# A change to a kernel

A Trainium2 kernel in raw Bass. Each change is traced through the code before it is run; then its result is given, and at the end why.

## The inputs

From the reference program:

~~~python
D_MODEL = 1024
BATCH = 1
SEQ = 512
DEPTH = 1
D_CONV = D_MODEL
CONV_WIDTH = 3
HEAD_DIM = 64
N_HEADS = D_MODEL // HEAD_DIM
N_KV_HEADS = N_HEADS // 8
GROUP = N_HEADS // N_KV_HEADS
WINDOW = 128
BLOCK = 128
N_BUCKETS = 32
MAX_DISTANCE = 128
D_FF = 4 * D_MODEL
EPS = 1e-6
NEG_INF = -1e30
Q_COLS = N_HEADS * HEAD_DIM
KV_COLS = N_KV_HEADS * HEAD_DIM
IN_COLS = 3 * D_CONV + Q_COLS + 2 * KV_COLS + 2 * D_MODEL
SPLITS = (D_CONV, 2 * D_CONV, 3 * D_CONV,
          3 * D_CONV + Q_COLS,
          3 * D_CONV + Q_COLS + KV_COLS,
          3 * D_CONV + Q_COLS + 2 * KV_COLS,
          3 * D_CONV + Q_COLS + 2 * KV_COLS + D_MODEL)
kernel_name = "hybrid_conv_swa_gated_block"
_drawn_inputs = setup_inputs
def setup_inputs(seed: int = 0) -> dict:
    key = jax.random.key(seed)
    ks = jax.random.split(key, 14)
    f32 = jnp.float32
    nrm = lambda k, shape, scale: jax.random.normal(k, shape, f32) * scale
    return {
        "x": nrm(ks[0], (BATCH, SEQ, D_MODEL), 1.0),
        "attn_norm_g": 1.0 + nrm(ks[1], (DEPTH, D_MODEL), 0.05),
        "w_in": nrm(ks[2], (DEPTH, D_MODEL, IN_COLS), D_MODEL ** -0.5),
        "conv_w": nrm(ks[3], (DEPTH, CONV_WIDTH, D_CONV), CONV_WIDTH ** -0.5),
        "w_conv_out": nrm(ks[4], (DEPTH, D_CONV, D_MODEL), D_CONV ** -0.5),
        "attn_sinks": nrm(ks[5], (DEPTH, N_HEADS), 0.5),
        "rel_bias": nrm(ks[6], (N_BUCKETS, N_HEADS), 0.5),
        "w_attn_out": nrm(ks[7], (DEPTH, Q_COLS, D_MODEL), Q_COLS ** -0.5),
        "w_o": nrm(ks[8], (DEPTH, D_MODEL, D_MODEL), D_MODEL ** -0.5),
        "mlp_norm_g": 1.0 + nrm(ks[9], (DEPTH, D_MODEL), 0.05),
        "w_up": nrm(ks[10], (DEPTH, D_MODEL, D_FF), D_MODEL ** -0.5),
        "w_down": nrm(ks[11], (DEPTH, D_FF, D_MODEL), D_FF ** -0.5),
        "final_norm_g": 1.0 + nrm(ks[12], (D_MODEL,), 0.05),
    }
def setup_inputs(seed=0):
    import zlib
    import numpy as np
    out = dict(_drawn_inputs(seed))
    spreads = {}
    factors = {'attn_sinks': 8.0}
    for name, (base, spread) in spreads.items():
        noise = np.random.default_rng([zlib.crc32(name.encode()), seed]).standard_normal(out[name].shape)
        drawn = base * np.exp(spread * noise) if base else spread * noise
        out[name] = __import__('jax').numpy.asarray(drawn.astype(out[name].dtype))
    for name, factor in factors.items():
        out[name] = (out[name] * factor).astype(out[name].dtype)
    return out
~~~

## The kernel

This version passes the check below. Parts that the changes do not touch are left out, as marked.

~~~python
from contextlib import ExitStack
import numpy as np
import concourse.bass as bass
from concourse import mybir
F32 = mybir.dt.float32
F32R = mybir.dt.float32r
ALU = mybir.AluOpType
ACT = mybir.ActivationFunctionType
P = 128
D = 1024
T = 512
KT = D // P
TB = T // P
# ... lines 14 to 27 left out
STAGES = 13
# ... lines 29 to 76 left out
    before = [m for m in range(n) if slots[m] == slots[n]]
# ... lines 78 to 83 left out
    if s > AO:
        return 9 + 3 * (up_no(s) - 4) + k
    return 3 * s - max(s - 1, 0) + k - (1 if seeded(s) else 0)
def copied_no(s, k):
    return 3 * up_no(s) + k
def home_of(s, name):
    if s == GC:
        return {"B11": 6, "B12": 13, "T3": 13, "T2": 2, "B21": 1, "B22": 1, "T4": 3, "T1": 10}[name]
    if name == "T4":
        return 6 if s < WO else 14 if s == WO else (12, 6)[(s - WO) % 2]
    if s == GA and name == "T1":
        return 13
    turn = {"T3": 0, "B12": 0, "B21": 1, "T1": 2}
    if name in turn:
        return (3, 4, 5 if s == AO else 10)[(s + turn[name]) % 3] if s < WO else (9, 10, 11)[(s - 3 + turn[name]) % 3]
    return {"B11": 0, "B22": 1, "T2": 2}[name] if s < WO else {"B11": 7, "B22": 1, "T2": 8}[name]
def frees(engine, half, t):
    return sum(FREES[KINDS[x]][half] == engine for x in range(t + 1))
class Pass:
    def __init__(self, reg, first, end):
        self.reg, self.first, self.end = reg, first, end
def at(f, x, step, it):
    if isinstance(it, int):
        return f(x + step * it)
    v = [f(x + step * i) for i in range(it.first, it.end)]
    slope = v[1] - v[0]
    assert all(b - a == slope for a, b in zip(v, v[1:]))
    return it.reg * slope + (v[0] - slope * it.first)
def keys_of(n):
    return ((1,), P) if isinstance(n, int) and n == 0 else ((0, 1), 0)
def index(it):
    return it if isinstance(it, int) else it.reg
def first_of(it):
    return it if isinstance(it, int) else it.first
def build(nc, x, attn_norm_g, w_in, conv_w, w_conv_out, attn_sinks, rel_bias, w_attn_out, w_o,
          mlp_norm_g, w_up, w_down, final_norm_g, out):
    ctx = ExitStack()
    with ctx:
        base = -(-nc.sbuf_base // 64) * 64
        top = [base]
        def place(name, shape, dt=F32, offset=None):
            size = 4 * int(np.prod(shape[1:]))
            if offset is None:
                offset = top[0]
                top[0] = -(-(offset + size) // 64) * 64
            return nc.alloc_sbuf_tensor_at(name, shape, dt, offset=offset)
        ring_at = top[0]
        raw = [place(f"raw{i}", [P, 1024]) for i in range(4)]
        wgt = [place(f"wgt{i}", [P, 2, 2048], F32R) for i in range(3)]
        h_at = top[0]
        h = place("h", [P, 2, KT, T], F32R)
        gates = place("gates", [P, 2, KT, T], offset=h_at)
        qa_at = top[0]
        qa = place("qa", [P, KT, T])
        y = place("y", [P, KT, T])
        one_at = top[0]
        bias = place("bias", [P, HEADS, 2 * P])
        qs = place("qs", [P, KT, 2, P], F32R)
        khi = place("khi", [P, KV, T], F32R)
        vnat = place("vnat", [P, TB, KV * HD])
        xn = place("xn", [P, TB, D], offset=one_at)
        mixed = place("mixed", [P, KT, T], offset=one_at)
        hid = place("hid", [P, KT, T], offset=one_at)
        res = place("res", [P, TB, D], offset=one_at + 4 * KT * T)
        top[0] = max(top[0], one_at + 4 * 2 * KT * T)
        two_at = top[0]
        klo = place("klo", [P, KV, T], F32R)
        pr = place("pr", [P, 2, 4, 2 * P])
        pt = place("pt", [P, 2, 2, 4 * P], F32R)
        vs = place("vs", [P, 2, KV, 2, HD], F32R)
        pv_low = place("pv_low", [HD, T])
        slot_at = [two_at + 2 * KT * T * i for i in range(3)] + [one_at + 6 * KT * T, two_at + 6 * KT * T]
        s_hi_tile = [place(f"s_hi_tile{i}", [P, 4, 2 * P], F32R, offset=o) for i, o in enumerate(slot_at)]
        s_lo_tile = [place(f"s_lo_tile{i}", [P, 4, 2 * P], F32R, offset=o + 2 * 4 * 4 * P) for i, o in enumerate(slot_at)]
        top[0] = max(top[0], two_at + 4 * 2 * KT * T)
        top[0] = max(top[0], two_at + 4 * 2 * KT * T)
        ta_at = top[0]
        ta = place("ta", [P, 2, T])
        tz_at = top[0]
        tz = place("tz", [P, 2, T + 2])
# ... lines 164 to 169 stand in the diff
        gfin = place("gfin", [P, D], offset=ty_at)
        BUF = 4 * 2048
        ring = [ring_at + BUF * i for i in range(8)]
        one, two = ([o + BUF * i for i in range(4)] for o in (one_at, two_at))
        home_at = [ring[7], ring[3], ring[1], ring[6], one[2], one[3], ring[4],
                   ring[1], qa_at + BUF, qa_at, ring[2], ring[7], ring[6], two[3], qa_at + 2 * BUF]
        high_at = [ring[5], ring[0]]
        home_raw = [place(f"home_raw{i}", [P, 2048], offset=o) for i, o in enumerate(home_at)]
        home_lo = [place(f"home_lo{i}", [P, 2048], F32R, offset=o) for i, o in enumerate(home_at)]
        high = [place(f"high{i}", [P, 2048], F32R, offset=o) for i, o in enumerate(high_at)]
        h2_at = [h_at, h_at + BUF, qa_at + 2 * BUF, qa_at + 3 * BUF, h_at + 2 * BUF, two[3], h_at + 3 * BUF]
        h2_hi = [place(f"h2_hi{i}", [P, 4, 2 * P], F32R, offset=o) for i, o in enumerate(h2_at)]
        h2_lo = [place(f"h2_lo{i}", [P, 4, 2 * P], F32R, offset=o + BUF // 2) for i, o in enumerate(h2_at)]
        h2_sum = [place(f"h2_sum{i}", [P, 4, 2 * P], offset=o + BUF // 2) for i, o in enumerate(h2_at)]
        h2_a11, h2_a12, h2_a21, h2_a22 = (place(n, [P, 4, 2 * P], offset=o) for n, o in (
            ("h2_a11", h2_at[M5]), ("h2_a12", h2_at[M3]), ("h2_a21", h2_at[M7]), ("h2_a22", h2_at[N4] + BUF // 2)))
        hs_at = [qa_at + 2 * BUF, qa_at + 3 * BUF, two[3], two_at + 4 * KV * T + 4 * 8 * 2 * P]
        hs_hi = [place(f"hs_hi{i}", [P, 4, 2 * P], F32R, offset=o) for i, o in enumerate(hs_at)]
        hs_lo = [place(f"hs_lo{i}", [P, 4, 2 * P], F32R, offset=o + BUF // 2) for i, o in enumerate(hs_at)]
        hs_sum = [place(f"hs_sum{i}", [P, 4, 2 * P], offset=two[2] + BUF // 2 if i == 1 else o + BUF // 2)
                  for i, o in enumerate(hs_at)]
        hs_part = place("hs_part", [P, 4, 2 * P], offset=hs_at[0])
        pr_at = two_at + 4 * KV * T
        q_at = {M1: ring[4], N2: ring[5], M6: pr_at, M5: one_at + BUF, M7: one[2], M3: ring[1], N4: pr_at}
        ql_at = {**q_at, M1: ring[0], N2: one_at, M6: ring[0]}
        q_raw = {i: place(f"q_raw{i}", [P, 2048], offset=o) for i, o in q_at.items() if i != N4}
        q_raw[N4] = q_raw[M6]
        q_lo = {i: place(f"q_lo{i}", [P, 2048], F32R, offset=o) for i, o in ql_at.items()}
        q_hi = [place(f"q_hi{i}", [P, 2048], F32R, offset=ring[6 + i]) for i in range(2)]
        g_hi, g_lo = (place(n, [P, 4, 2 * P], F32R, offset=one[3] + o) for n, o in (("g_hi", 0), ("g_lo", BUF // 2)))
        ident = place("ident", [P, P])
        pcol = place("pcol", [P, 5 * KT])
        rbt = place("rbt", [HEADS, BUCKETS])
        rrow_at = top[0]
        prow = place("prow", [5 * KT, P])
        ext = place("ext", [HEADS, 3 * P])
        rrow = place("rrow", [P, T], offset=rrow_at)
        vdif = place("vdif", [P, TB - 1, KV * HD], offset=rrow_at)
        sink = place("sink", [P, HEADS])
        eps = place("eps", [P, 1])
        ssq = place("ssq", [P, TB])
        rms = place("rms", [P, 2, TB])
        ss2 = place("ss2", [P, 3, TB])
        rr2 = place("rr2", [P, 2, TB])
        ss3 = place("ss3", [P, 2, TB])
        rms3 = place("rms3", [P, 3, TB])
        top_m = place("top_m", [P, 2, 4])
        neg_m = place("neg_m", [P, 2, 4])
        snk_d = place("snk_d", [P, 2, 4])
        den = place("den", [P, 2, 4])
        tot = place("tot", [P, 2, 4])
        rec = place("rec", [P, 2, 4])
        g1, g2 = 0, KT
        bias_rows = nc.dram_tensor("bias_rows", (HEADS, 3 * P), F32)
        h_sums = nc.dram_tensor("h_sums", (4, 2, P, 8 * P), F32)
        pair = [ctx.enter_context(nc.psum_tensor(f"pair{i}", [P, 2, T], F32)) for i in range(4)]
        bank = [pair[i // 2][:, i % 2, :] for i in range(8)]
        def region(s, i):
            chain, n2 = ((0, 1), (3, 0), (1, 3), (0, 1))[s] if s < WO else (0, 1) if is_up(s) else (1, 3)
            other = 3 if s == WO else 2
            return {N2: 2 if s == WO else n2, M5: other, M3: other}.get(i, chain)
        B_SC, B_PT, B_PV, B_VT = 2, 4, 6, 3
        B_KV, B_TILE = 2, 2
        Q_REGION = {N2: 0, M5: 2, M3: 2}
        def sem(name):
            return ctx.enter_context(nc.semaphore(name))
        x_in = [sem(f"x_in{b}") for b in range(TB)]
        raw_in = [sem(f"raw_in{i}") for i in range(4)]
        rows_in, table_in, bias_out, bias_in, out_done = (
            sem(n) for n in ("rows_in", "table_in", "bias_out", "bias_in", "out_done"))
        res_in = [sem(f"res_in{i}") for i in range(2)]
        hi_ready, lo_ready = sem("hi_ready"), sem("lo_ready")
        half_ready = [sem(f"half_ready{j}") for j in range(2)]
        free_act = [sem(f"free_act{j}") for j in range(2)]
        free_dve = [sem(f"free_dve{j}") for j in range(2)]
        ident_step, zeroed, ext_step = sem("ident_step"), sem("zeroed"), sem("ext_step")
        par_t, par_ready = sem("par_t"), sem("par_ready")
        sq_done, rms_step, xn_ready, xt_ready = sem("sq_done"), sem("rms_step"), sem("xn_ready"), sem("xt_ready")
        h_hi, h_ready = sem("h_hi"), sem("h_ready")
        wide = sem("wide")
# ... lines 250 to 359 left out
        def _(sp):
# ... lines 361 to 375 left out
            def load_x(b):
                sp.dma_start(xn[:, b, :], x[b * P:(b + 1) * P, :]).then_inc(x_in[b], 16)
# ... lines 378 to 481 left out
        def _(pool):
            g = nc.gpsimd
            g.memset(ident[:, :], 0.0).then_inc(ident_step, 1)
            g.memset(eps[:, :], EPS).then_inc(ident_step, 1)
            pool.wait_ge(ident_step, 2)
            g.affine_select(out=ident[:, :], in_=ident[:, :], compare_op=ALU.not_equal, fill=1.0, base=0,
                            pattern=[[-1, P]], channel_multiplier=1).then_inc(ident_step, 1)
# ... lines 489 to 549 left out
                mask(TB - 1, qd)
            for s in range(GA, STAGES):
                add_t3(s)
                if s == WO:
                    pool.wait_ge(s_lo, part_no(AO, M7) + 1)
                else:
                    wait_used(pool, s - 1, M1 if s == AO else M7)
                t1_first(s)
                t1_second(s)
            def gain(b):
                pool.wait_ge(ss3_ready, b + 1)
                ch = early(b)
                r = res[:, b, 512 * ch:512 * ch + 512]
                g.tensor_tensor(r, r, gfin[:, 512 * ch:512 * ch + 512], ALU.mult).then_inc(gained, 1)
            pool.wait_ge(gfin_in, 16)
            gain(0)
            gain(1)
        N_ZEROED = 1
        @block.tensor
        def _(pe):
            mm = nc.tensor.matmul
            def transposed_strip(s, step, it, t, tstep, rhs, hooks={}):
                first = first_of(it)
                w = wgt[weight_slot(s + step * first)][:, :, :].rearrange("p c (k n) -> p c k n", k=KT)
                quarters = [(j, e) for j in range(2) for e in range(2)]
                for q, (j, e) in enumerate(quarters):
                    if e == 0 and t + tstep * first > 0:
                        who = FREES[KINDS[t - 1 + tstep * first]][j]
                        wait(pe, (free_act if who == "A" else free_dve)[j],
                             at(lambda v: frees(who, j, v), t - 1, tstep, it))
                    if j == 0:
                        wait(pe, lo_ready, at(lambda v: 2 * v + e + 1, s, step, it))
                    for k in range(4 * e, 4 * e + 4):
                        half = cols(j * P, P)
                        wh, wl = w[:, 0, k, half], w[:, 1, k, half]
                        mm(bank[j][:, :], wh, rhs[:, 0, k, :], start=(k == 0), stop=False)
                        mm(bank[j][:, :], wh, rhs[:, 1, k, :], start=False, stop=False)
                        last = mm(bank[j][:, :], wl, rhs[:, 0, k, :], start=False, stop=(k == KT - 1))
                    if e == 1:
                        last.then_inc(half_ready[j], 1)
                    for f in hooks.get(q, ()):
                        f()
            def scores(n, qd):
                if qd == 0:
                    pe.wait_ge(free_dve[1], 1)
                    wait(pe, qs_ready, 2 * n + 2)
                wait(pe, logits, 4 * n + qd)
                kbs, lo = keys_of(n)
                keys = cols((n + kbs[0] - 1) * P, len(kbs) * P)
                for i in range(4):
                    head = 4 * qd + i
                    acc = bank[B_SC + i // 2][:, 256 * (i % 2) + lo:256 * (i % 2) + 256]
                    q = qs[:, head // 2, head % 2, :]
                    kg = head // (HEADS // KV)
                    mm(acc, q, khi[:, kg, keys], start=True, stop=False)
                    last = mm(acc, q, klo[:, kg, keys], start=False, stop=True)
                last.then_inc(qk_ready, 1)
            def transpose_probs(n, qd):
                wait(pe, p_ready, 4 * n + (qd + 1))
                wait(pe, pt_ready, 4 * n + qd)
                for i in range(4):
                    c = 2 * (i % 2) + i // 2
                    last = nc.tensor.transpose(bank[B_PT][:, c * P:(c + 1) * P], pr[:, qd % 2, i, P:2 * P], ident[:, :])
                last.then_inc(t_ready, 1)
            def values(n, qd):
                wait(pe, pt_ready, 4 * n + (qd + 1))
                if qd == 0:
                    wait(pe, vs_ready, n + 1)
                wait(pe, pv_out, 4 * n + qd)
                kg = qd // 2
                steps = [(kb, part) for kb in reversed(keys_of(n)[0]) for part in range(2)]
                for e, (kb, part) in enumerate(steps):
                    if e == 2:
                        wait(pe, pt_masked, 8 * n + (2 * qd - 6))
                    last = mm(bank[B_PV][:, :], vs[:, kb, kg, :, :].rearrange("p a d -> p (a d)"), pt[:, part, kb, :],
                              start=(e == 0), stop=(e == len(steps) - 1))
                last.then_inc(pv_ready, 1)
            def tile_place(k):
                return bank[B_TILE + k % 4][:, 2 * P * (k // 4):2 * P * (k // 4) + 2 * P]
            def x_transposes(b):
# ... lines 630 to 637 stand in the diff
                for _ in range(n):
# ... lines 639 to 647 stand in the diff
                at_ = Q_ORDER.index(i)
                whi, wlo = (t[:, :].rearrange("p (k n) -> p k n", k=4) for t in (q_hi[at_ % 2], q_lo[i]))
                if i in HS:
                    ahi, alo = hs_hi[HS.index(i)][:, :, :], hs_lo[HS.index(i)][:, :, :]
                else:
                    ahi, alo = (four_of(h[:, part, :, :], *{M1: (0, 0), N2: (0, 1), N4: (1, 1)}[i]) for part in range(2))
                acc = four(Q_REGION.get(i, 3))
                for kind in range(3):
                    w, a_ = ((whi, ahi), (whi, alo), (wlo, ahi))[kind]
                    early_ = i in (M1, N2)
                    if early_ and kind < 2:
                        order = [(k, f) for k in range(4) for f in range(4)]
                    elif early_:
                        order = [(k, f) for e in range(2) for f in range(4) for k in (2 * e, 2 * e + 1)]
                    else:
                        by_k = i == M6 and kind == 0
                        order = [(k, f) for k in range(4) for f in range(4)] if by_k else \
                            [(k, f) for f in range(4) for k in range(4)]
                        if kind == 0:
                            pe.wait_ge(q_high, 5 if i == M6 else at_ + 4)
                        elif kind == 2:
                            pe.wait_ge(q_low, at_ + 3)
                        if i in HS:
                            if kind == 0:
                                pe.wait_ge(hs_split, H_HIGHS[i] + 1)
                            elif kind == 1:
                                pe.wait_ge(hs_ready, H_SUMS[i] + 1)
                    seen = 0
                    for k, f in order:
                        if i == M6 and kind == 0 and (k, f) == (2, 0):
                            pe.wait_ge(q_high, 6)
                        if early_ and k + 1 > seen:
                            seen = k + 1
                            if kind == 0:
                                pe.wait_ge(h_hi, 4 * at_ + k + 1)
                                if k % 2 == 0:
                                    pe.wait_ge(q_high, 2 * at_ + k // 2 + 1)
                            elif kind == 1:
                                pe.wait_ge(h_ready, 4 * at_ + k + 1)
                            elif k % 2 == 0:
                                pe.wait_ge(q_low, 2 * at_ + k // 2 + 1)
                        last = mm(acc[:, f, :], w[:, k, f * P:(f + 1) * P], a_[:, k, :],
                                  start=(i in (M1, N2, M5) and kind == 0 and k == 0 and f % 2 == 0),
                                  stop=(kind == 2 and k == 3), skip_group_check=True)
                        if kind == 2 and k == 3 and f % 2 == 1:
                            last.then_inc(q_prod, 1)
                    if kind in between:
                        between[kind]()
            def late_transposes():
                pe.wait_ge(h_ready, 8)
                x_transposes(2)
                x_transposes(3)
            def kv_strip():
                w = wgt[weight_slot(S_KV)][:, :, :].rearrange("p c (k n) -> p c k n", k=KT)
                for j in range(2):
                    if j:
                        pe.wait_ge(wide, 4)
                    for at_, k in enumerate(KV_ORDER):
                        if j == 0:
                            pe.wait_ge(lo_ready, k // 4 + 1)
                            pe.wait_ge(h_ready, 8 + max(LATE_TILES.index(k), 1) + 1)
                        half = cols((1 - j) * P, P)
                        wh, wl = w[:, 0, k, half], w[:, 1, k, half]
                        first, end = at_ == 0, at_ == KT - 1
                        acc = bank[B_KV + j][:, :]
                        mm(acc, wh, h[:, 0, k, :], start=first, stop=False)
                        mm(acc, wh, h[:, 1, k, :], start=False, stop=False)
                        last = mm(acc, wl, h[:, 0, k, :], start=False, stop=end)
                    last.then_inc(half_ready[j], 1)
            q_product(M1)
            q_product(N2, {0: late_transposes})
            kv_strip()
            pe.wait_ge(q_c11_base, 1)
            def value_transposes():
                pe.wait_ge(free_act[0], 1)
                pe.wait_ge(free_dve[1], 1)
                for b in range(TB):
                    last = nc.tensor.transpose(bank[B_VT][:, b * P:(b + 1) * P], ty[:, 1, b * P:(b + 1) * P],
                                               ident[:, :])
                last.then_inc(vt_done, 1)
# ... lines 728 to 757 left out
            def residual_transposes(i, j, r):
                for k in range(4):
                    for b in range(2):
                        last = nc.tensor.transpose(four(r)[:, k, b * P:(b + 1) * P],
                                                   res[:, 2 * i + b, 512 * j + k * P:512 * j + (k + 1) * P], ident[:, :])
                last.then_inc(rt_ready, 1)
            def mixed_transposes(at_, r):
# ... lines 765 to 767 left out
                for k in range(4):
                    for b in range(2):
                        c = P * (k % 2)
                        last = nc.tensor.transpose(four(r)[:, k, b * P:(b + 1) * P],
                                                   four_of(mixed, i, j)[:, 2 * b + k // 2, c:c + P], ident[:, :])
                last.then_inc(mix_t, 1)
            def row_transposes():
                pe.wait_ge(rbc_ready, 1)
                pe.wait_ge(h2_raw, 12)
                for b in range(TB):
                    last = nc.tensor.transpose(bank[7][:, b * P:(b + 1) * P], rbc[:, b, :], ident[:, :])
                last.then_inc(rrow_t, 1)
# ... lines 780 to 784 left out
            def up_product(s, i, fresh, between=None):
# ... lines 786 to 788 left out
                for kind in range(3):
# ... lines 790 to 799 left out
                    for f in range(4):
                        for k in range(4):
                            last = mm(acc[:, f, :], w[:, k, f * P:(f + 1) * P], a_[:, k, :],
                                      start=(fresh and kind == 0 and k == 0 and f % 2 == 0),
                                      stop=(kind == 2 and k == 3), skip_group_check=True)
                        if kind == 2 and f % 2 == 1:
                            last.then_inc(prod, 1)
                    if between and kind == between[0]:
                        between[1]()
            def product(s, i, fresh, between={}):
# ... lines 810 to 819 left out
                for at_, (b, kind) in enumerate(order):
# ... lines 821 to 839 left out
                    for k in range(4):
                        last = mm(pair[region(s, i)][:, b, :], a_[:, k, b * P:(b + 1) * P], w[:, k, :],
                                  start=(fresh and kind == 0 and k == 0), stop=(kind == 2 and k == 3),
                                  skip_group_check=True)
                    if kind == 2:
                        last.then_inc(prod, 1)
# ... lines 846 to 938 left out
        def _(act):
# ... lines 940 to 957 left out
            act.wait_ge(ident_step, 2)
            a(rms[:, 0, 0:1], eps[:, :], ACT.Sqrt)
            def root(b):
                act.wait_ge(x_in[b], 16)
                a(ta[:, :, :].rearrange("p a n -> p (a n)"), xn[:, b, :], ACT.Square,
                  accum_out=ssq[:, b:b + 1]).then_inc(sq_done, 1)
                act.wait_ge(sq_done, b + 1)
                a(rms[:, 0, b:b + 1], ssq[:, b:b + 1], ACT.Sqrt, bias=eps[:, :], scale=1.0 / D).then_inc(root_done, 1)
# ... lines 966 to 1058 left out
            def stage_values(n):
# ... lines 1060 to 1062 left out
                for kb in keys_of(n)[0]:
                    last = a(vs[:, kb, :, 0, :], block_values(n, kb), ACT.Copy)
                last.then_inc(vs_hi, 1)
# ... lines 1066 to 1333 left out
                    a(rr2[:, 0, :], ss2[:, 2, :], ACT.Sqrt, bias=eps[:, :], scale=1.0 / D).then_inc(rr2_step, 1)
                if first:
                    h2_high(M7)
                else:
                    square(s, 0)
                high_part(s, M7)
                copy_out(s, zc12, M6, -1.0)
                if first:
                    act.wait_ge(rrow_t, 1)
                    a(rrow[:, :], bank[7], ACT.Copy).then_inc(rrow_ready, 1)
                    h2_high(M3)
                    h2_high(N4)
                    square(s, 0)
                s_high(s + 1, M1)
                high_part(s, M3)
                copy_out(s, zc22, M5)
                high_part(s, N4)
                square(s, 1)
                high_part(s + 1, M1)
                square(s, 2)
                s_high(s + 1, N2)
                high_part(s + 1, N2)
                square(s, 3)
                high_part(s + 1, M6)
                s_high(s + 1, M6)
                high_part(s + 1, M5)
                s_high(s + 1, M5)
                high_part(s + 1, M7)
                s_high(s + 1, M7)
                high_part(s + 1, M3)
                s_high(s + 1, M3)
                if s + 2 >= STAGES:
                    act.wait_ge(s_lo, part_no(STAGES - 1, M5) + 1)
                    for b in range(2):
                        early_squares(b)
                high_part(s + 1, N4)
                s_high(s + 1, N4)
                if s + 2 < STAGES:
                    high_part(s + 2, M1)
            for b in range(2, TB):
                early_squares(b)
            act.wait_ge(ss3_ready, TB)
            a(rms3[:, 0, :], ss3[:, 0, :], ACT.Identity, bias=eps[:, :], scale=1.0 / D).then_inc(root3_part, 1)
            act.wait_ge(root3_part, 1)
            def root_of(b):
                act.wait_ge(drained, drained_before(STAGES - 1) + 6 + b)
                act.wait_ge(ss3_ready, TB + b)
                sum_squares(b, 1 - early(b), 1)
                act.wait_ge(ss3_ready, TB + b + 1)
                a(rms3[:, 1, b:b + 1], ss3[:, 1, b:b + 1], ACT.Sqrt, bias=rms3[:, 0, b:b + 1],
                  scale=1.0 / D).then_inc(root3_done, 1)
            def scale_early(b):
                if b < 2:
                    act.wait_ge(gained, b + 1)
                else:
                    act.wait_ge(gained_late, b - 1)
                act.wait_ge(fin_step, b + 1)
                ch = early(b)
                a(res[:, b, 512 * ch:512 * ch + 512], res[:, b, 512 * ch:512 * ch + 512], ACT.Copy,
                  scale=rms3[:, 2, b:b + 1]).then_inc(out_early[b], 1)
            root_of(0)
            root_of(1)
            scale_early(0)
            root_of(2)
            scale_early(1)
            root_of(3)
            scale_early(3)
            act.wait_ge(out_early[3], 1)
            act.dma_start(out[rows_of(3), 512:D], res[:, 3, 512:D]).then_inc(out_done, 16)
        @block.vector
        def _(dve):
            v = nc.vector
            def lo_chunks(s, step=0, it=0, chunks=(0, 1)):
                s1 = s + step * first_of(it)
                for e in chunks:
                    wait(dve, hi_ready, at(lambda w: 2 * w + e + 1, s, step, it))
                    w = wgt[weight_slot(s1)]
                    v.tensor_tensor(w[:, 1, 1024 * e:1024 * e + 1024], raw[raw_slot(2 * s1 + e)][:, :],
                                    f32(w[:, 0, 1024 * e:1024 * e + 1024]), ALU.subtract).then_inc(lo_ready, 1)
            def scale_x(b):
# ... lines 1414 to 1420 stand in the diff
                v.tensor_tensor(q_lo[i][:, c], q_raw[i][:, c], f32(q_hi[at_ % 2][:, c]), ALU.subtract).then_inc(q_low, 1)
            def q_low_part(i):
                at_ = Q_ORDER.index(i)
                dve.wait_ge(q_high, at_ + 4)
                if i == M6:
                    dve.wait_ge(q_prod, 2)
                v.tensor_tensor(q_lo[i][:, :], q_raw[i][:, :], f32(q_hi[at_ % 2][:, :]), ALU.subtract).then_inc(q_low, 1)
            def tile_of(k):
                return bank[B_TILE + k % 4][:, 2 * P * (k // 4):2 * P * (k // 4) + 2 * P]
            def tile_high(k):
                dve.wait_ge(xt_ready, k + 1)
                v.tensor_scalar(h[:, 0, k, 0:2 * P], tile_of(k), pcol[:, g1 + k:g1 + k + 1], None, ALU.mult
                                ).then_inc(h_hi, 1)
            def tile_low(half, at_, k):
                if half:
                    dve.wait_ge(h_hi, 8 + 2 * (at_ // 2) + 2)
                    if at_ < 2:
                        dve.wait_ge(wide, 2)
                else:
                    dve.wait_ge(h_hi, at_ + 1)
                t = cols(2 * P * half, 2 * P)
                v.scalar_tensor_tensor(out=h[:, 1, k, t], in0=tile_of(k), scalar=pcol[:, g1 + k:g1 + k + 1],
                                       in1=f32(h[:, 0, k, t]), op0=ALU.mult, op1=ALU.subtract).then_inc(h_ready, 1)
# ... lines 1444 to 1453 stand in the diff
            for k in range(4):
                tile_low(0, k, k)
            q_low_half(M1, 0)
            q_low_half(M1, 1)
            scale_x(2)
            for k in range(4, 8):
                tile_low(0, k, k)
            scale_x(3)
            q_low_half(N2, 0)
            q_low_half(N2, 1)
            late_low(0)
            lo_chunks(S_KV, chunks=(0,))
            late_low(1)
            lo_chunks(S_KV, chunks=(1,))
            late_low(2)
            late_low(3)
            def h_part(part, i, j):
                return f32(four_of(h[:, part, :, :], i, j))
            def step_done(n):
                dve.wait_ge(hs_step, n)
            def h_s3():
                dve.wait_ge(wide, 8)
                v.tensor_tensor(hs_part[:, :, :], h_part(0, 0, 0), four_of(qa, 1, 0), ALU.subtract).then_inc(hs_step, 1)
                step_done(1)
                v.tensor_tensor(hs_sum[0][:, :, :], hs_part[:, :, :], h_part(1, 0, 0), ALU.add).then_inc(hs_step, 1)
            def h_s2():
                step_done(2)
                v.scalar_tensor_tensor(out=hs_sum[1][:, :, :], in0=four_of(qa, 1, 1), scalar=-1.0, in1=hs_sum[0][:, :, :],
                                       op0=ALU.mult, op1=ALU.subtract).then_inc(hs_step, 1)
            def h_s1():
                step_done(3)
                v.tensor_tensor(hs_sum[2][:, :, :], h_part(0, 0, 0), hs_sum[1][:, :, :], ALU.add).then_inc(hs_step, 1)
                step_done(4)
                v.tensor_tensor(hs_sum[2][:, :, :], hs_sum[2][:, :, :], h_part(1, 0, 0), ALU.add).then_inc(hs_step, 1)
            def h_s4():
                step_done(3)
                v.tensor_tensor(hs_sum[3][:, :, :], h_part(0, 0, 1), hs_sum[1][:, :, :], ALU.add).then_inc(hs_step, 1)
                step_done(6)
                v.tensor_tensor(hs_sum[3][:, :, :], hs_sum[3][:, :, :], h_part(1, 0, 1), ALU.add).then_inc(hs_step, 1)
            def sum_low(i):
                dve.wait_ge(hs_split, H_HIGHS[i] + 1)
                k = HS.index(i)
                v.tensor_tensor(hs_lo[k][:, :, :], hs_sum[k][:, :, :], f32(hs_hi[k][:, :, :]), ALU.subtract
                                ).then_inc(hs_ready, 1)
            def q_sum_t2():
                dve.wait_ge(q_t3_in, 16)
                for e in range(2):
                    c = cols(1024 * e, 1024)
                    v.tensor_tensor(q_raw[M6][:, c], q_raw[M1][:, c], q_raw[M7][:, c], ALU.add).then_inc(q_t2, 1)
            def q_add(i, j, of, base, done, op):
                dve.wait_ge(base, 1)
                dve.wait_ge(q_prod, 2 * Q_ORDER.index(of) + 2)
                c = four_of(qa, i, j)
                v.tensor_tensor(c, c, four(Q_REGION.get(of, 3)), op).then_inc(done, 1)
            h_s3()
            h_s2()
            q_sum_t2()
            sum_low(M6)
            h_s1()
            q_low_part(M6)
            sum_low(M5)
            q_add(0, 0, N2, q_c11_base, q_c11, ALU.add)
            q_low_part(M5)
            sum_low(M7)
            q_low_part(M7)
            h_s4()
            for kg in range(KV):
                src = slice(HD * kg, HD * kg + HD)
                dve.wait_ge(k_hi, 2 * kg + 2)
                for up in range(2):
                    i = v.scalar_tensor_tensor(out=klo[HD * up:HD * up + HD, kg, :], in0=bank[B_KV + 1][src, :],
                                               scalar=SCALE, in1=f32(khi[src, kg, :]), op0=ALU.mult,
                                               op1=ALU.subtract)
            i.then_inc(free_dve[1], 1)
            sum_low(M3)
            q_low_part(M3)
            q_add(1, 1, M7, q_c22_base, q_c22, ALU.subtract)
            dve.wait_ge(vt_done, 1)
            v.tensor_copy(vnat[:, :, :], bank[B_VT][:, :].rearrange("p (b n) -> p b n", b=TB)).then_inc(v_ready, 1)
            q_low_part(N4)
# ... lines 1534 to 1546 left out
            def add_bias(n, qd):
# ... lines 1548 to 1558 left out
                v.tensor_scalar(neg_m[:, qd % 2, :], top_m[:, qd % 2, :], -1.0, None, ALU.mult)
# ... lines 1560 to 1564 left out
            def normalise(n, qd):
# ... lines 1566 to 1571 left out
                for i in range(4):
                    w = pr[:, s, i, P:2 * P]
                    i_ = v.tensor_scalar(w, w, rec[:, s, i:i + 1], None, ALU.mult)
# ... lines 1575 to 1585 left out
            def conv(n, it, j):
                dve.wait_ge(half_ready[j], at(lambda w: w + 1, S_MIX + 1, 3, it))
                dve.wait_ge(free_act[j], at(lambda w: frees("A", j, w), S_MIX, 3, it))
                v.tensor_tensor(tz[:, j, 2:T + 2], bank[j][:, :], ta[:, j, :], ALU.mult).then_inc(free_dve[j], 1)
# ... lines 1590 to 1592 left out
                v.tensor_scalar(ty[:, j, :], tz[:, j, 2:T + 2], tap(2), None, ALU.mult).then_inc(conv1, 1)
                for i in (1, 0):
                    dve.wait_ge(conv1, n * 6 + (3 * j + 2 - i))
                    v.scalar_tensor_tensor(out=ty[:, j, :], in0=tz[:, j, i:T + i], scalar=tap(i), in1=ty[:, j, :],
                                           op0=ALU.mult, op1=ALU.add).then_inc(conv1, 1)
            def conv_gate(n, it, j):
                dve.wait_ge(half_ready[j], at(lambda w: w + 1, S_MIX + 2, 3, it))
                wait(dve, conv1, n * 6 + (3 * j + 3))
                v.tensor_tensor(y[:, cols(n * 2 + j, 1), :], bank[j][:, :].rearrange("p (a n) -> p a n", a=1),
                                ty[:, j:j + 1, :], ALU.mult).then_inc(free_dve[j], 1)
# ... lines 1603 to 1694 left out
            def s2(s):
# ... lines 1696 to 1700 left out
                v.scalar_tensor_tensor(out=sum_of(s, 2)[:, :, :], in0=a_part(s, 1, 1), scalar=-1.0, in1=a_part(s, 1, 0),
                                       op0=ALU.mult, op1=ALU.subtract).then_inc(sums(s), 1)
# ... lines 1703 to 1733 left out
            def h2_s3_s2():
# ... lines 1735 to 1737 left out
                v.scalar_tensor_tensor(out=h2_sum[M6][:, :, :], in0=h2_a22[:, :, :], scalar=-1.0, in1=h2_sum[M7][:, :, :],
                                       op0=ALU.mult, op1=ALU.subtract).then_inc(h2_sums, 1)
# ... lines 1740 to 1773 left out
            def gate_conv(at_):
# ... lines 1775 to 1777 left out
                v.tensor_tensor(u, u, src[:, :, :], ALU.mult).then_inc(gated, 1)
            def gate_attn(at_):
# ... lines 1780 to 1782 left out
                v.tensor_tensor(u, u, src[:, :, :], ALU.mult).then_inc(weighed, 1)
# ... lines 1784 to 1788 left out
            def relu(s, at_):
# ... lines 1790 to 1796 left out
                v.scalar_tensor_tensor(out=z[:, :, :], in0=src[:, :, :], scalar=0.0, in1=factors, op0=ALU.max,
                                       op1=ALU.mult).then_inc(relu_done, 1)
# ... lines 1799 to 1936 left out
            def gain(b):
# ... lines 1938 to 1940 left out
                v.tensor_tensor(r, r, gfin[:, 512 * ch:512 * ch + 512], ALU.mult).then_inc(gained_late, 1)
            def scale_late(b):
# ... lines 1943 to 1945 left out
                v.scalar_tensor_tensor(out=r, in0=r, scalar=rms3[:, 2, b:b + 1], in1=gfin[:, 512 * ch:512 * ch + 512],
                                       op0=ALU.mult, op1=ALU.mult).then_inc(out_late, 1)
            for s in range(WO + 1, STAGES, 2):
                last = s + 2 > STAGES - 1
# ... lines 1950 to 1979 left out
                if last:
                    drain(s + 1, 1, 0, 0, N2, ALU.add)
                more = 1 if last else 0
# ... lines 1983 to 1992 left out
                if last:
# ... lines 1994 to 1996 left out
                if last:
# ... lines 1998 to 2015 left out
            v.tensor_scalar(res[:, 2, 512:D], res[:, 2, 512:D], rms3[:, 2, 2:3], None, ALU.mult).then_inc(out_early[2], 1)
# ... lines 2017 to 2035 left out
~~~

## The check

Each version is built for the chip and then run in the instruction-level simulator with its race detector on. The run must end, and the outputs must be finite and agree with the reference within bounds. A version can fail by a data race, a semaphore race, a deadlock, NaN or inf, wrong values, a read of memory that it has not written, or a refusal by the build. The simulator fills memory that was never written with NaN and refuses most reads of bytes that still belong to an earlier tile.

## Change 1, to the kernel above

~~~diff
--- before.py
+++ after.py
@@ -164,6 +164,7 @@
         ty_at = top[0]
         ty = place("ty", [P, 2, T])
         rbc = place("rbc", [P, TB, P], offset=ty_at + 4 * T)
+        diag = place("diag", [P, TB, P], offset=ty_at)
         zc11, zc12, zc22 = (place(n, [P, 4, 2 * P], offset=o) for n, o in
                             (("zc11", ta_at), ("zc12", tz_at), ("zc22", ty_at)))
         m2_sum, m1_sum = (place(n, [P, 4, 2 * P], offset=o) for n, o in (("m2_sum", ta_at), ("m1_sum", tz_at)))
@@ -630,8 +631,8 @@
                 pe.wait_ge(xn_ready, b + 1)
                 for n in range(4):
                     for k in (n, n + 4):
-                        last = nc.tensor.transpose(tile_place(k)[:, P * (b % 2):P * (b % 2) + P],
-                                                   xn[:, b, k * P:(k + 1) * P], ident[:, :])
+                        last = mm(tile_place(k)[:, P * (b % 2):P * (b % 2) + P], xn[:, b, k * P:(k + 1) * P],
+                                  diag[:, b, :], start=True, stop=True)
                     if b % 2:
                         last.then_inc(xt_ready, 1)
             def idle_transposes(n):
@@ -639,9 +640,9 @@
                     nc.tensor.transpose(bank[KT - 2][:, 3 * P:T], ident[:, :], ident[:, :])
             pe.wait_ge(ident_step, 3)
             idle_transposes(28)
-            x_transposes(0)
             pe.wait_ge(rows_in, 16 * 3)
             nc.tensor.transpose(bank[KT - 1][:, T - 5 * KT:T], prow[:, :], ident[0:5 * KT, 0:5 * KT]).then_inc(par_t, 1)
+            x_transposes(0)
             x_transposes(1)
             idle_transposes(4)
             def q_product(i, between={}):
@@ -1414,7 +1415,7 @@
                 dve.wait_ge(root_done, b + 1)
                 v.reciprocal(rms[:, 1, b:b + 1], rms[:, 0, b:b + 1]).then_inc(rms_step, 1)
                 dve.wait_ge(rms_step, b + 1)
-                v.tensor_scalar(xn[:, b, :], xn[:, b, :], rms[:, 1, b:b + 1], None, ALU.mult).then_inc(xn_ready, 1)
+                v.tensor_scalar(diag[:, b, :], ident[:, :], rms[:, 1, b:b + 1], None, ALU.mult).then_inc(xn_ready, 1)
             def q_low_half(i, e):
                 at_, c = Q_ORDER.index(i), cols(1024 * e, 1024)
                 dve.wait_ge(q_high, 2 * at_ + e + 1)
@@ -1444,10 +1445,11 @@
             def late_low(n):
                 for at_ in (2 * n, 2 * n + 1):
                     tile_low(1, at_, LATE_TILES[at_])
+            dve.wait_ge(ident_step, 3)
             scale_x(0)
-            scale_x(1)
             dve.wait_ge(par_t, 1)
             v.tensor_copy(pcol[:, :], bank[KT - 1][:, T - 5 * KT:T]).then_inc(par_ready, 1)
+            scale_x(1)
             dve.wait_ge(par_ready, 1)
             for k in range(4):
                 tile_high(k)
~~~

### Trace

1. Hunks in order.
 - New `diag` `[P, TB, P]` at `ty_at`.
 - `x_transposes(b)`: eight transposes of `xn` become matmuls against `diag[:, b, :]`.
 - PE order: the `prow` transpose into `bank[7]` and its `rows_in` wait move before `x_transposes(0)`.
 - `scale_x(b)`: DVE writes `diag[:, b, :]` from `ident`, no longer `xn` in place; `xn_ready` still increments.
 - DVE start: new `ident_step >= 3` wait; the `pcol` copy moves before `scale_x(1)`.

2. Does `diag` overlap anything live? It spans 4·128·4 = 2048 bytes, `ty_at` to `ty_at+2048`, exactly `ty[:, 0, :]`. `rbc` starts at `ty_at + 4 * T` = +2048, so it is disjoint. `value_transposes` reads `ty[:, 1, ...]`, also in the upper half. `zc22` and `gfin` cover it, but serve later stages. `top[0]` is not moved, so space does not grow.

3. Can a printed writer of `ty[:, 0]` reach `diag` while PE reads it? The last read is block 3 in `late_transposes`, called inside `q_product(N2, {0: late_transposes})`, before `kv_strip`. `conv` first writes `ty[:, 0, :]` after waiting on `half_ready[0]` for a later strip and on `conv`'s product. PE completes matmuls in program order, so that increment follows every `diag` read. Some `ty` users are in left-out lines, but the visible phase split leaves the lower half unused until `conv`.

4. Is the formula right? Matmul computes `lhsT.T @ rhs`. With `lhsT = xn[:, b, k*P:(k+1)*P]` (token, feature) and a diagonal `rhs`, element (feature d, token t) is x[t,d]·rms[t]. `ident` row t times `rms[:, 1, b]` puts rms[t] on the diagonal, so the result equals the old scaled transpose. Both operands are F32, 128 rows and 128 moving columns, in SBUF, with fp32 output of 512 bytes inside one bank. Other products are zeros times finite x. Rounding stays at fp32 level; plain F32 operands are not the F32R type of the split products.

5. Is `xn` still ordered for PE, which now reads the DMA's bytes? `root(b)` waits `x_in[b] >= 16`, its Square leads through `sq_done` to `root_done`, DVE waits `root_done >= b+1`, and its `diag` write increments `xn_ready`; PE waits `xn_ready >= b+1`. For b = 0 that is 1, for b = 1 it is 2, for b = 3 it is 4. The chain covers the full 16 of the DMA. `rms` is guarded by `rms_step >= b+1`.

6. Does a later overwriter of `xn` lose protection? `q_lo[N2]` at `one_at` covers 8192 bytes, blocks 0 and 1. DVE writes it after its eight `tile_low(0, ...)` steps; their inputs came through `xt_ready` increments made after b = 1. All eight tiles are waited through `h_hi`, so PE has finished both blocks. Blocks 2 and 3 lie under `q_raw[M5]`, whose load is in left-out lines, but its needed release is the same PE completion as before. The removed DVE write only removes an access. No printed instruction reads scaled `xn` elsewhere.

7. Is `ident` ready for DVE? Pool makes two memsets, waits 2, then `affine_select` raises `ident_step` to 3. DVE waits 3 before `scale_x(0)`. `eps` and `ident` writes are both covered by that value.

8. Does the reorder create a cycle? PE: ident 3, `rows_in` 48, parameter transpose (`par_t` 1), then `xn_ready` 1. DVE: ident 3, `root_done` 1, `diag` 0 (`xn_ready` 1), `par_t` 1, copy, `scale_x(1)` (`xn_ready` 2). The transpose needs nothing from DVE, and the row loads' issue is unmoved. ACT's roots for blocks 0 and 1 need only x loads and `eps`. No cycle.

9. PSUM: tiles use banks 2 to 5; for k = 0, 4 both halves of bank 2 are written, k = 3, 7 bank 5. The copy reads bank 7 while PE may write 2 to 5: different banks. M1 later enters banks 6 and 7 after `h_hi`; DVE's own `tile_high` follows `par_ready`.

10. Does `start=True` harm accumulation? The Trainium skill's PSUM page says `first_mm` clears bits, not data, over the bank and written quadrants. Each tile matmul is complete in itself, so cleared neighbour bits cost nothing. Late blocks rewrite the banks only after `h_ready >= 8`; M1 accumulates in pair 3 and N2 in pair 0, outside banks 2 to 5. DVE and PE stay separated by `xt_ready` and `h_ready` as counted.

11. No fault follows. The riskiest access is `diag` in `ty[:, 0]`; `conv`'s `half_ready` wait closes the printed reuse, leaving only unseen `ty` users as risk. The forecast is a pass.

Verdict before the run: it passes the check (chance of passing: 85 in 100).

### Result

The version passed the check.

## Why change 1 passed

A near version failed with a data race:

~~~text
RaceCondition: Single-core race (core 0)
READ(ident_181) without proper synchronization with prior op WRITE(ident_181) which is Pool instruction #8, but this READ is only synchronized with Pool instructions through #6.
Prior Instruction I-412 :  PL TensorScalarAffineSelect out=[dt.float32@ident_181_set:[[128, 128], [1, 128]]] in=[R[Pool_val_1065353216_413], dt.float32@ident_181_set:[[128, 128], [1, 128]]] base=0 pattern=[[-1, 128]] channel_multiplier=1 compare_op=AluOpType.not_equal fill_value=nan  update:S[ident_step]++1
[cut]
~~~

From that version to this one:

~~~diff
--- before.py
+++ after.py
@@ -1446,4 +1446,5 @@
                 for at_ in (2 * n, 2 * n + 1):
                     tile_low(1, at_, LATE_TILES[at_])
+            dve.wait_ge(ident_step, 3)
             scale_x(0)
             dve.wait_ge(par_t, 1)
~~~

`scale_x` now reads `ident[:, :]` on DVE, which the printed DVE code before the change did not do. Pool writes `ident` twice: a memset, then `affine_select`, whose increment brings `ident_step` to 3. The added `dve.wait_ge(ident_step, 3)` before `scale_x(0)` orders every DVE read of `ident` behind both.

The near version differs only by that line. There DVE's indirect path to Pool is `root_done`: ACT had waited only `act.wait_ge(ident_step, 2)`, which covers the two memsets. The message matches: a READ of `ident` is unsynchronized with Pool #8, `TensorScalarAffineSelect`, and synchronized only through #6, likely the second memset. The reader is not named; it is likely the first `scale_x` read, since PE waits `pe.wait_ge(ident_step, 3)`. The rule, from code and message: a wait that reaches only the increment of an earlier writer does not cover the last writer.

The rest holds as printed. `xn_ready` follows `x_in[b]` through `root_done`, so PE reads loaded `xn`. `diag` is 2048 bytes, exactly `ty[:, 0, :]`, and `rbc` starts just past it. The moved `pcol` copy waits for `par_t`, which the moved PE transpose raises without needing DVE. What the near version would do on a chip is not run.

The trace in hindsight. The forecast was right. Step 7 decided it: it counted two memsets and the `affine_select` to 3 and matched that with DVE's new wait, the line whose removal fails. Step 3's "the visible phase split leaves the lower half unused until `conv`", step 6's release of blocks 2 and 3 under `q_raw[M5]`, and step 2's account of `zc22` and `gfin` rested partly on left-out lines; the pass settles those reuse doubts for the simulator only. Step 11 placed the main risk in `diag` over `ty`; the near run shows that the new `ident` read was a place that breaks without its wait.

To carry over. When a change makes an engine read a constant that another engine builds in several instructions, check that its wait reaches the last writer's increment; an indirect chain through a third engine may cover only the earlier ones.
